# A change to a kernel

A Trainium2 kernel in raw Bass. Each change is traced through the code before it is run; then its result is given, and at the end why.

## The inputs

From the reference program:

~~~python
D_MODEL = 1024
BATCH = 1
SEQ = 256
DEPTH = 1
GRID_W = 64
CTX_LEN = 256
D_MIX = D_MODEL
CONV_CH = D_MIX // 2
CONV_WIDTH = 31
N_HEADS = 8
HEAD_DIM = (D_MIX - CONV_CH) // N_HEADS
ATTN_W = N_HEADS * HEAD_DIM
NA_ROWS = 8
NA_COLS = 16
QB_W = 16
KB_W = 32
N_EXPERTS = 16
D_EXPERT = 2048
EC_FACTOR = 2
N_MOD = 6
EPS = 1e-6
NEG_INF = -1e30
W_IN_COLS = 2 * CONV_CH + 3 * ATTN_W
DEPTH_2 = 2
CHUNK = 64
Q_BLOCK = 128
N_A_LAYERS = DEPTH_2 // 2
N_B_LAYERS = DEPTH_2 - N_A_LAYERS
NEG = -1e30
A_HEADS = 16
A_HEAD_DIM = D_MODEL // A_HEADS
IDX_HEADS = 8
IDX_DIM = 64
TOPK_MAX = 256
A_IN_COLS = A_HEADS * A_HEAD_DIM + 2 * A_HEAD_DIM + IDX_HEADS * IDX_DIM + IDX_DIM + IDX_HEADS
N_BUCKETS = 32
MAX_DISTANCE = 128
B_HEADS = 16
QK_NOPE = 64
QK_ROPE = 32
QK_DIM = QK_NOPE + QK_ROPE
V_DIM = 64
KV_LORA = 256
Q_LORA = 384
ROPE_THETA = 10000.0
D_FF = 4 * D_MODEL
_drawn_inputs = setup_inputs
def setup_inputs(seed=0):
    out = dict(first_inputs(seed))
    for name, value in second_inputs(seed + 1).items():
        if name != "x":
            out[name + "_2"] = value
    return out
def setup_inputs(seed=0):
    import zlib
    import numpy as np
    out = dict(_drawn_inputs(seed))
    spreads = {}
    factors = {'norm_mix_g': 3.491,
     'conv_b': 2.843,
     'conv_ln_g': 3.9,
     'conv_ln_b': 3.824,
     'rpb': 5.154,
     'norm_ffn_g': 2.805,
     'a_q_norm_2': 8.0,
     'a_k_norm_2': 8.0,
     'kv_norm_2': 8.0,
     'kv_lora_norm_2': 8.0,
     'k_norm_2': 8.0,
     'b_attn_norm_2': 8.0,
     'b_q_lora_norm_2': 8.0,
     'b_q_norm_2': 8.0}
    for name, (base, spread) in spreads.items():
        noise = np.random.default_rng([zlib.crc32(name.encode()), seed]).standard_normal(out[name].shape)
        drawn = base * np.exp(spread * noise) if base else spread * noise
        out[name] = jnp.asarray(drawn.astype(out[name].dtype))
    for name, factor in factors.items():
        out[name] = (out[name] * factor).astype(out[name].dtype)
    return out
~~~

## The kernel

This version passes the check below. Parts that the changes do not touch are left out, as marked.

~~~python
from contextlib import ExitStack
import numpy as np
import concourse.bass as bass
from concourse import mybir
F32 = mybir.dt.float32
F32R = mybir.dt.float32r
ALU = mybir.AluOpType
ACT = mybir.ActivationFunctionType
AX = mybir.AxisListType.X
P = 128
T = 256
NT = T // P
D = 1024
KD = D // P
# ... lines 15 to 21 left out
NA_HEADS = 8
# ... lines 23 to 37 left out
QK_NOPE, QK_ROPE, QK_DIM = 64, 32, 96
KV_LORA, Q_LORA = 256, 384
D_FF = 4 * D
SLOTS = 6
SLOT = 4096
RAW = SLOTS // 2
EARLY = SLOTS - 2
FC = 512
N_FC = D_FF // FC
C_ID, C_TRI, C_ONE, C_IOTA, C_COL, C_COS, C_SIN, C_REV, C_CHR, C_END = (
# ... lines 48 to 50 left out
V_CB, V_LG, V_LB, V_KVL, V_QL, V_AQ, V_AK, V_KN, V_QN, V_END = 72, 76, 80, 84, 86, 89, 90, 91, 92, 93
def constants():
# ... lines 53 to 76 left out
    half, exact = N_BUCKETS // 2, N_BUCKETS // 4
# ... lines 78 to 83 left out
class Banks:
    def __init__(self, full, free, chunk_used):
        self.full, self.free, self.chunk_used = full, free, chunk_used
        self.fills, self.signals, self.at, self.last, self.marks = [0] * 8, [0] * 8, {}, 7, {}
    def add(self, name, chunk=None, among=range(8)):
# ... lines 89 to 91 left out
        self.last = b
# ... lines 93 to 116 left out
        self.eng, self.sem, self.n, self.turn = eng, sem, 0, 0
# ... lines 118 to 125 left out
def two_blocks(nc, I, out, rel_scratch):
    ctx = ExitStack()
    with ctx:
# ... lines 129 to 131 left out
        def sem(name):
            if name not in sems:
                sems[name] = ctx.enter_context(nc.semaphore(name))
            return sems[name]
        REGIONS = {"ring": [SLOTS, SLOT], "xn": [NT, D], "feat": [4096], "big": [6144], "mid": [4096], "low": [4096],
# ... lines 137 to 139 left out
        ring_r, xn_r, feat_r, big_r, mid_r, low_r, prob_r = (sb(n + "_parts", [P] + w, F32R) for n, w in REGIONS.items())
        con = sb("con", [P, C_END])
        x = sb("x", [P, NT, D])
        brow = sb("brow", [P, 3, 512])
# ... lines 144 to 147 left out
        A1 = sb("A1", [P, 2, KD])
# ... lines 149 to 168 left out
        ident, tri, ones, reverse, chkmask_r = (con[:, c:c + P] for c in (C_ID, C_TRI, C_ONE, C_REV, C_CHR))
        iota, colmask = con[:, C_IOTA:C_IOTA + CAP], con[:, C_COL:C_COL + GRID_W]
# ... lines 171 to 177 left out
        bias = cut(big, 0, NT, NA_HEADS, T)
# ... lines 179 to 182 left out
        brow2 = big[:, 5632:6144]
        bias_row = [brow[:, 0, :], brow[:, 1, :], brow2]
        xnf = xn[:, :, :].rearrange("p t d -> p (t d)")
        qT1 = cut(xnf, 0, 4, T)
        kT1 = cut(mid, 0, 4, 512)
        v1 = cut(mid, 2048, 4, 512)
        browf = brow[:, :, :].rearrange("p a b -> p (a b)")
        pexp = [browf[:, 512 * i:512 * i + 512] for i in range(3)]
        pT = [cut(prob, 512 * i, 4, P) for i in range(4)]
        tmp = low[:, 1536:2048]
        G, Gw, gfin = cut(big, 4096, NT, 512), cut(big, 5120, NT, 512), cut(prob, 0, D)
        sgx, xsT, hid, hidT = low[:, 1536:2048], cut(low, 2048, KD, CAP), low[:, 2304:2816], cut(low, 2816, 4, P)
        S4, gst, ysb = low[:, 3328:3584], cut(low, 3584, NT, 4, CAP), prob[:, 1024:1536]
        affT, work16 = low[0:N_EXP, 3840:4096], prob[0:N_EXP, 1536:1792]
        hA = cut(prob, 0, KD, T)
# ... lines 198 to 209 left out
        rel2 = [browf[:, 512 * i:512 * (i + 1)] for i in range(2)]
# ... lines 211 to 216 left out
        q_squares = [cut(v, 0, NT, HEADS // 2, QK_DIM) for v in (browf, xnf)]
# ... lines 218 to 220 left out
        boT = parts(big_r, 0, KD, T)
        bo = cut(xnf, 0, NT, D)
        uT = [parts(prob_r, 0, 4, T), parts(big_r, 4096, 4, T), parts(xn_r[:, :, :].rearrange("p t d -> p (t d)"), 0, 4, T)]
        relu_sb = [browf[:, 512 * i:512 * (i + 1)] for i in range(2)]
        def cols(w, a, b):
            return w[:, a:b].rearrange("(k p) n -> p k n", p=P)
        w_mod, w_in, w_out = I["w_mod"][0], I["w_in"][0], I["w_out"][0]
        chunks = []
        def chunk(src):
            chunks.append(src)
            return len(chunks) - 1
        def mod_chunk(r, kp):
            return chunk(w_mod[2 * P * kp:2 * P * (kp + 1), 2048 * r:2048 * (r + 1)].rearrange("(k p) n -> p k n", p=P))
        mods = {(0, kp): mod_chunk(0, kp) for kp in range(4)}
        proj = {}
        for i, name in enumerate("agqkv"):
            proj[name] = chunk(cols(w_in, 512 * i, 512 * (i + 1)))
            if i:
                mods[1, i - 1] = mod_chunk(1, i - 1)
        for kp in range(4):
            mods[2, kp] = mod_chunk(2, kp)
        wo1 = [chunk(cols(w_out, 512 * n, 512 * (n + 1))) for n in range(2)]
        FIRST_EXP = len(chunks)
        PER_EXP = 12
        chunks += [None] * (PER_EXP * N_EXP)
        FIRST_SPLIT = len(chunks)
        A_CUTS = [(1024, 1536), (1536, A_COLS), (0, 512), (512, 1024)]
        pa_c = [chunk(cols(I["a_w_in_2"][0], a, b)) for a, b in A_CUTS]
        wo2 = [chunk(cols(I["a_w_o_2"][0], 512 * n, 512 * (n + 1))) for n in range(2)]
        first_mlp = [len(chunks)]
        chunks += [None] * (2 * N_FC)
        dkv_c, dq_c = chunk(cols(I["w_dkv_2"], 0, KV_LORA + QK_ROPE)), chunk(cols(I["b_w_dq_2"][0], 0, Q_LORA))
        ukv_c = chunk(cols(I["w_ukv_2"], 0, HEADS * 2 * HD))
        uq_c = [chunk(cols(I["b_w_uq_2"][0], 768 * n, 768 * (n + 1))) for n in range(2)]
        wo3 = [chunk(cols(I["b_w_o_2"][0], 512 * n, 512 * (n + 1))) for n in range(2)]
        first_mlp.append(len(chunks))
        chunks += [None] * (2 * N_FC)
        def mlp_chunk(layer, c, down):
            return first_mlp[layer] + (2 * c + 2 - (c == N_FC - 1) if down else max(2 * c - 1, 0))
        def mlp_src(layer, c, down):
            if down:
                return I["mlp_w_down_2"][layer, bass.ds(c * FC, FC), :].rearrange("(k p) n -> p k n", p=P)
            return I["mlp_w_up_2"][layer, :, bass.ds(c * FC, FC)].rearrange("(k p) n -> p k n", p=P)
        early_split = list(proj.values())
        extra = (mid, big[:, 0:SLOT], feat)
        X_MID, X_BIG, X_FEAT = range(SLOTS, SLOTS + len(extra))
        RING = (4, 5, 2, 3, 0, 1)
        FIRST_SLOTS = RING[0:4] + (X_MID, X_BIG) + RING[4:6] + (X_FEAT,) + RING[0:3]
        def ring_at(n):
            if n >= FIRST_SPLIT:
                n = FIRST_SPLIT + (n - FIRST_SPLIT) % RAW
# ... lines 272 to 278 stand in the diff
        def high_slot(n):
            return EARLY + early_split.index(n) % 2 if n < FIRST_EXP else RING[(ring_at(n) + RAW) % SLOTS]
        def place(n):
            return ring[:, slot(n), :] if slot(n) < SLOTS else extra[slot(n) - SLOTS]
        def loads(n):
            return slot_full[slot(n)], 16 * sum(1 for m in range(n + 1) if slot(m) == slot(n))
        def last_user(n, s):
            return max([m + 1 for m in range(n) if slot(m) == s or m in early_split and high_slot(m) == s], default=0)
# ... lines 287 to 290 left out
        def held_as(n, src):
            k, w = src.shape[1], src.shape[2]
            return place(n)[:, 0:k * w].rearrange("p (k n) -> p k n", k=k)
        def loaded(n, width):
            return place(n)[:, 0:width]
# ... lines 296 to 302 stand in the diff
            return SLOT if chunks[n] is None else chunks[n].shape[1] * chunks[n].shape[2]
        slot_full = [sem(f"slot_full{s}") for s in range(SLOTS + len(extra))]
        chunk_used = sem("chunk_used")
        banks = Banks([sem(f"bank_full{b}") for b in range(8)], [sem(f"bank_free{b}") for b in range(8)], chunk_used)
        def group(*names, chunk=None, among=range(8)):
            for i, name in enumerate(names):
                banks.add(name, chunk if i == len(names) - 1 else None, among)
        group("cvec", "vT")
        group("mod0", chunk=mods[0, 3])
        group("rel", "cw", *(f"xT{i}" for i in range(4)), "modT0")
        CONV = (bank[4], bank[5])
        lower = range(4)
        group("a0", "a1", chunk=proj["a"], among=lower)
        group(*(f"cT{i}" for i in range(4)), among=range(4, 8))
        group("g0", among=lower)
        group("g1", chunk=proj["g"], among=lower)
        group("mod1", among=[6], chunk=mods[1, 3])
        group("q0", "q1", chunk=proj["q"], among=lower)
        group("k0", "k1", "k2", "k3", chunk=proj["k"], among=lower)
        V_ORDER = (2, 3, 0, 1)
        group(*(f"v{i}" for i in V_ORDER), chunk=proj["v"], among=lower)
# ... lines 324 to 336 left out
        TURN1, ROW0, ROW1, CONV_TURN, TURN2, ROWS23 = 1, 3, 5, 12, 13, 15
        group("mod2", among=[7], chunk=mods[2, 3])
        attention_groups("na", N_AT, range(6), {
            TURN1: [("modT1", 6)], ROW0: [("bc0", 6)], ROW1: [("bc1", 6)], CONV_TURN: [("yc0", None), ("yc1", None)],
# ... lines 341 to 420 left out
        def drained(name):
            b, n, _, _ = banks.at[name]
            return banks.free[b], n + 1
        def bk(name):
            return bank[banks.bank(name)]
        GATE, UP, MISC, TURN = bank[0], bank[1], bank[2], bank[3]
        SUM = bank[4:8]
        def mvec(m, who, k):
            n = 2 * m + k // 4
            return modT[:, n // 4, k % 4, n % 4, who:who + 1]
# ... lines 431 to 441 left out
        block = ctx.enter_context(nc.Block())
        @block.sync
        def _(sp):
            def stream(n, src, reuse=0, turn=0):
# ... lines 446 to 456 stand in the diff
                if i < 8:
                    w = I["w_gate" if i < 4 else "w_up"][0, e, 2 * P * (i % 4):2 * P * (i % 4 + 1), :]
                else:
                    w = I["w_down"][0, e, 4 * P * (i - 8):4 * P * (i - 7), :]
                return w.rearrange("(p k) n -> p k n", p=P)
            for i in range(PER_EXP):
                if slot(FIRST_EXP + i) in (X_MID, X_BIG):
                    sp.wait_ge(*banks.filled(f"naO{N_AT - 1}"))
                if slot(FIRST_EXP + i) == X_FEAT:
                    sp.wait_ge(chunk_used, wo1[1] + 1)
                stream(FIRST_EXP + i, expert_src(0, i))
            for i in range(PER_EXP):
                stream(FIRST_EXP + PER_EXP + i, expert_src(1, i))
            with sp.Fori(2, N_EXP) as e:
                for i in range(PER_EXP):
                    stream(FIRST_EXP + 2 * PER_EXP + i, expert_src(e, i), turn=(e - 2) * PER_EXP)
            for n in range(FIRST_SPLIT, first_mlp[0]):
                stream(n, chunks[n])
            def stream_mlp(layer):
                for c, down in ((0, False), (1, False), (0, True)):
                    stream(mlp_chunk(layer, c, down), mlp_src(layer, c, down))
                with sp.Fori(0, (N_FC - 2) // 3) as b:
                    for i in range(3):
                        stream(mlp_chunk(layer, 2 + i, False), mlp_src(layer, 3 * b + 2 + i, False), turn=6 * b)
                        stream(mlp_chunk(layer, 1 + i, True), mlp_src(layer, 3 * b + 1 + i, True), turn=6 * b)
                stream(mlp_chunk(layer, N_FC - 1, True), mlp_src(layer, N_FC - 1, True))
            stream_mlp(0)
            for n in range(first_mlp[0] + 2 * N_FC, first_mlp[1]):
                stream(n, chunks[n])
            stream_mlp(1)
            for t in range(NT):
                sp.wait_ge(sem("x_out"), t + 1)
                sp.dma_start(out[0, t * P:(t + 1) * P, :], x[:, t, :]).then_inc(sem("st_out"), 16)
            sp.wait_ge(sem("st_out"), 16 * NT)
        @block.gpsimd
        def _(pool):
            pool.memset(brow[:, 0:2, :], 0.0).then_inc(sem("brow_zero"), 1)
            pool.memset(brow2, 0.0).then_inc(sem("brow_zero"), 1)
            for v, g in ((V_KN, I["k_norm_2"].rearrange("(a d) -> a d", a=1)), (V_QN, I["b_q_norm_2"])):
                pool.dma_start(v_rows[v:v + 1, 0:QK_DIM], g).then_inc(sem("ld_gains"), 16)
                pool.dma_start(v_rows[v:v + 1, QK_DIM:P], g[:, 0:P - QK_DIM]).then_inc(sem("ld_gains"), 16)
            def weights_low(n):
                width = width_of(n)
                pool.wait_ge(sem("w_high"), split_no(n) + 1)
                pool.tensor_tensor(low_part(n, width), loaded(n, width), high(n, width).bitcast(F32), ALU.subtract)\
                    .then_inc(sem("w_low_in"), 1)
            rpb = I["rpb"]
            def bias_rows(qr):
                for h in range(NA_HEADS):
                    p0 = GRID_W * (1 - qr % 2)
                    src = bass.AP(rpb.tensor, (h * RPB_R + NA_ROWS - 1 - qr) * RPB_C + NA_COLS - GRID_W,
# ... lines 508 to 524 stand in the diff
            pool.wait_ge(sem("xf"), 2 * NT)
            pool.wait_ge(sem("rel_saved"), 16)
            pool.dma_start(strips, bass.AP(rel_scratch.tensor, 0, [[1, P], [REL, HEADS], [1, 384]]))\
                .then_inc(sem("ld_strips"), 16)
            pool.memset(low[:, 3072:3840], 0.0).then_inc(sem("pad_cleared"), 1)
            def split_low(n):
                width = width_of(n) // 8
                pool.wait_ge(sem("w_high"), high_no(n) + 1)
                for part in range(8):
                    cs = slice(width * part, width * (part + 1))
                    last = pool.tensor_tensor(low_part(n, 8 * width)[:, cs], loaded(n, 8 * width)[:, cs],
                                              high(n, 8 * width)[:, cs].bitcast(F32), ALU.subtract)
# ... lines 537 to 553 left out
            def split_both(n):
                width = width_of(n) // 8
                full, count = loads(n)
                pool.wait_ge(full, count)
                pool.wait_ge(chunk_used, last_user(n, high_slot(n)))
                for part in range(8):
                    cs = slice(width * part, width * (part + 1))
                    pool.tensor_copy(high(n, 8 * width)[:, cs], loaded(n, 8 * width)[:, cs]).then_inc(sem("w_high_pool"), 1)
# ... lines 562 to 565 left out
            for rows, at, after in ((kT3, C_MK, dq_c), (qT3, C_MQ, uq_c[1])):
                pool.wait_ge(chunk_used, after + 1)
# ... lines 568 to 573 left out
        def _(act):
# ... lines 575 to 590 left out
            for v, name in ((V_AQ, "a_q_norm_2"), (V_AK, "a_k_norm_2")):
                for half in range(2):
                    act.dma_start(v_rows[v:v + 1, HD * half:HD * (half + 1)], I[name]).then_inc(sem("ld_rows"), 16)
            act.dma_start(onehot[0:N_BUCKETS, :], I["bucket_rows"]).then_inc(sem("ld_rel"), 16)
            act.dma_start(rel_tab[0:N_BUCKETS, :], I["rel_bias_2"]).then_inc(sem("ld_rel"), 16)
            act.dma_start(cw_rows[0:TAPS, :], I["conv_w"][0]).then_inc(sem("ld_cw"), 16)
            act.wait_ge(sem("brow_zero"), 2)
            b_mod = I["b_mod"][0].rearrange("(r j c) -> j r c", r=3, j=4)
            for who in range(2):
                act.dma_start(brow[who:who + 97:32, 0:2, :], b_mod[:, 0:2, :]).then_inc(sem("ld_brow"), 16)
                act.dma_start(brow2[who:who + 97:32, :], b_mod[:, 2, :]).then_inc(sem("ld_brow"), 16)
            def warm_root():
                link(act.activation(warm, eps, ACT.Sqrt))
            def rms(name, src, junk, width, ready=None, tiles=range(NT)):
                ss, rs, _ = norms[name]
                for t in tiles:
                    for w in ready(t) if ready else ():
                        act.wait_ge(*w)
                    link(act.activation(junk[:, t, 0:width], src[:, t, 0:width], ACT.Square, accum_out=ss[:, t:t + 1]))
                    act.activation(rs[:, t:t + 1], ss[:, t:t + 1], ACT.Sqrt, bias=eps, scale=1.0 / width)\
# ... lines 611 to 622 left out
            def weights_high(n, b=0, part=0, of=1, gain=None):
                width = width_of(n)
                cs = slice(width * part // of, width * (part + 1) // of)
                if part == 0:
                    full, count = loads(n)
                    act.wait_ge(full, b * (16 * 6 // RAW) + count)
                    if last_user(n, high_slot(n)):
                        act.wait_ge(chunk_used, b * 6 + last_user(n, high_slot(n)))
                if gain is None:
                    last = act.activation(high(n, width)[:, cs], loaded(n, width)[:, cs], ACT.Copy)
                else:
                    for k in range(KD):
                        last = act.activation(split_as(n, KD, width // KD)[0][:, k, :], held_as(n, chunks[n])[:, k, :], ACT.Copy,
# ... lines 636 to 641 stand in the diff
                    if who:
                        act.wait_ge(*banks.filled("cT3"))
# ... lines 644 to 654 stand in the diff
            inputs_high(0, "xT")
            act.wait_ge(sem("ld_ctx"), 16)
            rms("rc", ctxt, xn, D)
            weights_high(proj["g"])
            act.dma_start(wr[:, :, :], I["w_router"][0].rearrange("(k p) e -> p k e", p=P)).then_inc(sem("ld_wr"), 16)
            for dst, src in ((kn_bc, I["k_norm_2"].rearrange("(a d) -> a d", a=1)), (qn_bc, I["b_q_norm_2"])):
                act.dma_start(dst[:, :], src[:, QK_NOPE:].to_broadcast([P, QK_ROPE])).then_inc(sem("ld_kn"), 16)
            weights_high(proj["q"])
# ... lines 663 to 667 left out
            weights_high(proj["k"])
            for i in range(2):
                act.wait_ge(*banks.filled(f"q{i}"))
                act.activation(qT1[:, 2 * i:2 * i + 2, :].rearrange("p a (t b) -> p (a t) b", t=NT)[:, :, ::-1],
                               bk(f"q{i}")[:, :].rearrange("p (a b) -> p a b", a=4), ACT.Copy, scale=HD ** -0.5).then_inc(banks.drain_sem(f"q{i}"), 1)
            weights_high(proj["v"])
            act.wait_ge(sem("rel_saved"), 16)
            for dst, name, order in ((kT1, "k", range(4)), (v1, "v", V_ORDER)):
                for i in order:
# ... lines 677 to 679 left out
                    act.activation(dst[:, i, :], bk(f"{name}{i}")[:, :], ACT.Copy)\
                        .then_inc(banks.drain_sem(f"{name}{i}"), 1)
            def attend(pre, step, out, signal, last_exp=None):
                def exp(i):
                    _, n, heads = step(i)
                    act.wait_ge(sem(pre + "_max"), i + 1)
                    for h in range(heads):
                        last = act.activation(pexp[i % 3][:, h * n:(h + 1) * n], bk(f"{pre}S{i}")[:, h * n:(h + 1) * n],
                                              ACT.Exp, bias=at_m[:, i % 4, h:h + 1], accum_out=at_s[:, i % 4, h:h + 1])
                    last.then_inc(banks.drain_sem(f"{pre}S{i}"), 1)
                def output(i):
                    dst, src = out(i)
                    act.wait_ge(*banks.filled(f"{pre}O{i}"))
                    act.activation(dst, src, ACT.Copy).then_inc(signal(i), 1)
                exp(0)
                for i in range(N_AT):
# ... lines 696 to 702 left out
                    act.activation(pT[i % 4][:, 0:n, :], bk(f"{pre}T{i}")[:, 0:n * P].rearrange("p (a b) -> p a b", a=n),
                                   ACT.Copy).then_inc(banks.drain_sem(f"{pre}T{i}"), 1)
# ... lines 705 to 707 left out
            def attend_pairs(pre, parts_out, between=None, scale=None):
# ... lines 709 to 716 left out
                def high_out(j):
                    rows, tokens = pair_rows(j)
                    act.wait_ge(*banks.filled(f"{pre}X{j}"))
                    act.activation(parts_out[0][:, rows, tokens],
                                   bk(f"{pre}X{j}")[:, 0:T].rearrange("p (a b) -> p a b", a=2), ACT.Copy).then_inc(sem(pre + "_hi"), 1)
                exp(0)
                for i in range(N_AT):
# ... lines 724 to 727 left out
                    act.activation(pT[i % 4][:, 0:n, :], bk(f"{pre}T{i}")[:, 0:n * P].rearrange("p (a b) -> p a b", a=n),
                                   ACT.Copy).then_inc(banks.drain_sem(f"{pre}T{i}"), 1)
# ... lines 730 to 739 left out
            for i in range(2):
                act.wait_ge(*banks.filled(f"yT{i}"))
                for m in (2 * i, 2 * i + 1):
                    last = act.activation(mixT[:, m, :], bk(f"yT{i}")[:, (m % 2) * T:(m % 2 + 1) * T], ACT.Silu,
                                          bias=vT[:, V_LB + m:V_LB + m + 1], scale=vT[:, V_LG + m:V_LG + m + 1])
                last.then_inc(banks.drain_sem(f"yT{i}"), 1)
            def parts_high(name, dst, n=4, v=None):
                for i in range(n):
# ... lines 748 to 751 left out
                    else:
                        for k in (2 * i, 2 * i + 1):
                            last = act.activation(dst[0][:, k, :], bk(f"{name}{i}")[:, (k % 2) * T:(k % 2 + 1) * T], ACT.Copy,
                                                  scale=vT[:, v + k:v + k + 1])
                    last.then_inc(sem("hi_out"), 1)
            def mlp_units(layer):
                n0 = 2 * N_FC * layer
                def units(c, turn=0):
                    for half in range(2):
                        if half == 0:
                            act.wait_ge(sem("ml_up"), turn + (N_FC * layer + c + 1))
                        else:
                            act.wait_ge(chunk_used, 2 * turn + (mlp_chunk(layer, c, False) + 1))
# ... lines 765 to 785 left out
            with act.Fori(0, N_EXP) as e:
                act.wait_ge(chunk_used, e * PER_EXP + FIRST_EXP + 4)
# ... lines 788 to 802 left out
            act.wait_ge(*loads(pa_c[0]))
            act.wait_ge(chunk_used, last_user(pa_c[0], high_slot(pa_c[0])))
            for half in range(2):
                cs = slice(SLOT // 2 * half, SLOT // 2 * (half + 1))
                act.activation(high(pa_c[0], SLOT)[:, cs], loaded(pa_c[0], SLOT)[:, cs], ACT.Copy)\
                    .then_inc(sem("w_high" if half else "pa_high"), 1)
            parts_high("hT", hA2, v=V_A)
            weights_high(pa_c[1])
            act.activation(rs, ss, ACT.Sqrt, bias=eps, scale=1.0 / D).then_inc(sem("rf_root"), 1)
            weights_high(pa_c[2])
            def project_out(i):
                a, b = A_CUTS[i]
                act.wait_ge(*banks.filled(f"pa{i}1"))
                act.activation(pa[:, 1, a:b], bk(f"pa{i}1")[:, 0:b - a], ACT.Copy).then_inc(banks.drain_sem(f"pa{i}1"), 1)
# ... lines 817 to 827 left out
            def query_root(i):
                act.wait_ge(sem("q_ss"), i - 1)
                n = NT * HEADS // 2
                cs = slice(n * (i - 2), n * (i - 1))
                act.activation(hs[1][:, cs], hs[0][:, cs], ACT.Sqrt, bias=eps, scale=1.0 / HD).then_inc(sem("q_root"), 1)
# ... lines 833 to 835 left out
            act.activation(mask_r, ident, ACT.Copy, scale=NEG).then_inc(sem("mask_r"), 1)
            weights_high(pa_c[3])
            act.wait_ge(*banks.filled("kiT"))
            act.activation(kiT, bk("kiT")[:, :].rearrange("p (a b) -> p a b", a=2), ACT.Copy).then_inc(banks.drain_sem("kiT"), 1)
# ... lines 840 to 851 left out
            def queries_out(pair):
                for i in pair:
                    act.wait_ge(*banks.filled(f"q2T{i}"))
                    act.activation(qT2[:, 2 * i:2 * i + 2, :], bk(f"q2T{i}")[:, :].rearrange("p (a b) -> p a b", a=2), ACT.Copy,
                                   scale=vT[:, V_AQ:V_AQ + 1]).then_inc(banks.drain_sem(f"q2T{i}"), 1)
# ... lines 857 to 876 left out
            def latents_high(name, dst, v, k0, nk):
                act.wait_ge(*banks.filled(name))
                for k in range(nk):
                    last = act.activation(dst[0][:, k0 + k, :], bk(name)[:, k * T:(k + 1) * T], ACT.Copy,
                                          scale=vT[:, v + k0 + k:v + k0 + k + 1])
# ... lines 882 to 901 left out
            for n in range(4):
                act.wait_ge(*banks.filled(f"ukv1{n}"))
                act.activation(kv[:, 1, 4 * n:4 * n + 4, :], bk(f"ukv1{n}")[:, :].rearrange("p (a b) -> p a b", a=4),
                               ACT.Copy).then_inc(banks.drain_sem(f"ukv1{n}"), 1)
# ... lines 906 to 920 left out
            def heads_out(name, dst, v, pairs):
                for i in pairs:
                    act.wait_ge(*banks.filled(f"{name}{i}"))
                    act.activation(dst[0:QK_DIM, 2 * i:2 * i + 2, :],
                                   bk(f"{name}{i}")[0:QK_DIM, :].rearrange("p (a b) -> p a b", a=2), ACT.Copy,
                                   scale=vT[0:QK_DIM, v:v + 1]).then_inc(banks.drain_sem(f"{name}{i}"), 1)
            heads_out("k3T", kT3, V_KN, range(4))
            act.wait_ge(sem("q3_ss"), 2)
            act.activation(qs[1], qs[0], ACT.Sqrt, bias=eps, scale=1.0 / QK_DIM).then_inc(sem("q3_root"), 1)
# ... lines 930 to 943 left out
        def _(pe):
# ... lines 945 to 947 left out
            def used(ins):
                ins.then_inc(chunk_used, 1)
            def end(ins, name):
                ins.then_inc(chunk_used if banks.at[name][3] is not None else banks.fill_sem(name), 1)
            def turn_tokens(src, name, n=4, order=ident, ready=None):
# ... lines 953 to 963 left out
            def token_major(name, hT, w, n0, width):
                banks.wait_free(pe, name)
                for k in range(w.shape[1]):
                    last = pe.matmul(bk(name)[:, 0:width], hT[:, k, n0:n0 + P], w[:, k, 0:width],
                                     start=(k == 0), stop=(k == w.shape[1] - 1))
                end(last, name)
            def need_split(n, turn=0):
                if n < FIRST_EXP:
                    pe.wait_ge(sem("w_low_in"), split_no(n) + 1)
                elif n in pool_split:
                    pe.wait_ge(sem("w_low_pool"), pool_split.index(n) + 1)
                else:
                    pe.wait_ge(sem("w_low"), n - FIRST_SPLIT + 1 + turn - sum(m < n for m in pool_split))
# ... lines 977 to 980 left out
            def token_major_split(name, hT, w, n0, width, turned=None, ready=None):
                banks.wait_free(pe, name)
                nk = w[0].shape[1]
                for k in range(nk):
                    if turned and k % 2 == 0:
                        pe.wait_ge(*drained(f"{turned}{k // 2}"))
                    if ready:
                        ready(k)
# ... lines 989 to 995 stand in the diff
                n = mods[r, kp]
                need(n)
                if kp == 0:
                    banks.wait_free(pe, f"mod{r}")
                for kk in range(2):
                    k = 2 * kp + kk
# ... lines 1002 to 1005 left out
            def mod_turn(r):
                pe.wait_ge(*drained(f"mod{r}"))
                banks.wait_free(pe, f"modT{r}")
                for c in range(4):
                    last = pe.transpose(bk(f"modT{r}")[:, c * P:(c + 1) * P], modrow[r][:, c * P:(c + 1) * P], ident)
# ... lines 1011 to 1016 left out
            end(pe.transpose(bk("vT")[:, 0:V_END], v_rows[0:V_END, :], ident[0:V_END, 0:V_END]), "vT")
# ... lines 1018 to 1022 left out
            for m in range(4):
                last = pe.transpose(bk("cw")[:, m * P:m * P + TAPS], cw_rows[0:TAPS, m * P:(m + 1) * P],
                                    ident[0:TAPS, 0:TAPS])
            end(last, "cw")
# ... lines 1027 to 1041 stand in the diff
                    if i % 2 == 1:
                        end(last, g)
            for name in "agqkv":
                if name == "k":
                    pe.wait_ge(*drained("cT3"))
                if name != "v":
                    feature_major(name, proj[name], hx if name == "k" else hx[0:1])
                else:
                    need_split(proj["v"])
                    for i in V_ORDER:
                        token_major_split(f"v{i}", hx[i // 2], split_as(proj["v"], KD, 512), (i % 2) * P, 512)
                if name == "a":
                    turn_tokens(ctxt, "cT", ready="rc_xn")
                else:
                    mod_products(1, "gqkv".index(name))
# ... lines 1057 to 1062 left out
            def conv_turn():
                pe.wait_ge(sem("conv_tap"), 4 * TAPS)
                for t in range(NT):
                    banks.wait_free(pe, f"yc{t}")
                    for m in range(4):
                        last = pe.transpose(bk(f"yc{t}")[:, m * P:(m + 1) * P], acc[:, m, t * P:(t + 1) * P], ident)
# ... lines 1069 to 1095 left out
            def attend_pairs(pre, scores, outputs, token_out, order, between=None):
# ... lines 1097 to 1110 left out
                for i in range(N_AT + 2):
                    if i + 2 < N_AT:
                        score_group(i + 2)
                    if i < N_AT:
# ... lines 1115 to 1117 left out
                        for b in range(2 * n // P):
                            last = pe.transpose(bk(f"{pre}T{i}")[:, b * P:(b + 1) * P], pexp[i % 3][:, b * P:(b + 1) * P], ident)
# ... lines 1120 to 1126 left out
                                last = pe.matmul(bk(f"{pre}O{i - 1}")[:, HD * h:HD * (h + 1)], pT[(i - 1) % 4][:, h * nb + b, :],
                                                 outputs(i - 1, h, b), start=(b == 0), stop=(b == nb - 1))
                        end(last, f"{pre}O{i - 1}")
                    if i >= 3 and i % 2:
# ... lines 1131 to 1136 stand in the diff
            pe.wait_ge(*drained("q1"))
            pe.wait_ge(*drained("k3"))
            pe.wait_ge(*drained("v3"))
            def na_outputs(i):
# ... lines 1141 to 1144 left out
            def na_between(i):
                if i == TURN1:
# ... lines 1147 to 1462 left out
        def _(dve):
# ... lines 1464 to 1489 left out
            def weights_low(n, turn=0, part=0, of=1):
                width = width_of(n)
                cs = slice(width * part // of, width * (part + 1) // of)
                if part == 0:
                    dve.wait_ge(sem("w_high"), high_no(n) + 1 + turn)
                last = dve.tensor_tensor(low_part(n, width)[:, cs], loaded(n, width)[:, cs], high(n, width)[:, cs].bitcast(F32),
                                         ALU.subtract)
                if part == of - 1:
                    last.then_inc(sem("w_low"), 1)
# ... lines 1499 to 1512 left out
            def mod_row(r):
                dve.wait_ge(*banks.filled(f"mod{r}"))
                dve.wait_ge(sem("ld_brow"), 64)
                dve.tensor_tensor(modrow[r], bk(f"mod{r}")[:, :], bias_row[r], ALU.add)\
                    .then_inc(banks.drain_sem(f"mod{r}"), 1)
# ... lines 1518 to 1521 left out
            def scale_vector(dst, m, who, v):
                for j in range(2):
                    n = 2 * m + j
                    last = dve.scalar_tensor_tensor(out=dst[:, 4 * j:4 * j + 4], in0=modT[:, n // 4, :, n % 4, who], scalar=1.0,
                                                    in1=vT[:, v + 4 * j:v + 4 * j + 4], op0=ALU.add, op1=ALU.mult)
                return last
            dve.wait_ge(*banks.filled("rel"))
# ... lines 1529 to 1534 stand in the diff
            for who in range(2):
                for j in range(2):
                    dve.scalar_tensor_tensor(out=A1[:, who, 4 * j:4 * j + 4], in0=turned[:, :, 2 + j, who], scalar=1.0,
                                             in1=vT[:, V_MIX + 4 * j:V_MIX + 4 * j + 4], op0=ALU.add, op1=ALU.mult)\
                        .then_inc(sem("A1"), 1)
            dve.wait_ge(sem("A1"), 4)
            mod_columns(0)
            dve.wait_ge(*drained("modT0"))
            for who, name in enumerate(("xT", "cT")):
# ... lines 1544 to 1553 stand in the diff
                if who == 0:
                    for t in range(NT):
                        normed("rc", ctxt, ctxt, D, t).then_inc(sem("rc_xn"), 1)
            dve.wait_ge(sem("pad_zero"), 1)
# ... lines 1558 to 1566 left out
            def conv(i):
# ... lines 1568 to 1570 left out
                def tap(b, j, out):
                    m = 2 * i + b
                    dve.wait_ge(sem("conv_tap"), n0 + 2 * j + (b - 1))
                    dve.scalar_tensor_tensor(out=out, in0=vpad[:, m, bass.ds(j, T)], scalar=cw[:, m, bass.ds(j, 1)],
                                             in1=run[b], op0=ALU.mult, op1=ALU.add).then_inc(sem("conv_tap"), 1)
                for b in range(2):
                    m = 2 * i + b
                    dve.tensor_scalar(run[b], vpad[:, m, 0:T], cw[:, m, 0:1], vT[:, V_CB + m:V_CB + m + 1],
                                      ALU.mult, ALU.add).then_inc(sem("conv_tap"), 1)
# ... lines 1580 to 1582 left out
                for b in range(2):
                    tap(b, TAPS - 1, acc[:, 2 * i + b, :])
            gated(0)
            gated(1)
# ... lines 1587 to 1593 stand in the diff
                dst = g1bc[:, 512 * i:512 * (i + 1)] if i < 2 else g2y[rows, :]
                dve.tensor_copy(dst, bk(f"bc{i}")[rows, :]).then_inc(banks.drain_sem(f"bc{i}"), 1)
            def conv_moments():
                for t in range(NT):
# ... lines 1598 to 1602 left out
                last.then_inc(sem("ln_var"), 1)
            def conv_normed():
                dve.wait_ge(sem("ln_sd"), 1)
                link(dve.reciprocal(ln_r, ln_sd))
# ... lines 1607 to 1612 stand in the diff
                last = dve.tensor_tensor(v, v, colmask.unsqueeze(1).to_broadcast([P, 32, GRID_W]), ALU.add)
            link(last)
            def attend(pre, step, add_biases, out=None, between=None):
                def maxima(i):
# ... lines 1617 to 1621 left out
                def probabilities(i):
# ... lines 1623 to 1626 left out
                    for h in range(heads):
                        p = pexp[i % 3][:, h * n:(h + 1) * n]
                        last = dve.tensor_scalar(p, p, r[:, h:h + 1], None, ALU.mult)
                    last.then_inc(sem(pre + "_probs"), 1)
                def low_outputs(i):
                    dve.wait_ge(sem(pre + "_hi"), i + 1)
                    hi, src = out(i, 0)
                    dve.tensor_tensor(out(i, 1)[0], src, hi.bitcast(F32), ALU.subtract).then_inc(banks.drain_sem(f"{pre}O{i}"), 1)
# ... lines 1635 to 1646 left out
            def attend_pairs(pre, add_biases, token_out, parts_out, between=None, scales=None):
# ... lines 1648 to 1665 left out
                def low_out(j):
                    rows, tokens = pair_rows(j)
                    dve.wait_ge(sem(pre + "_hi"), j + 1)
                    dve.tensor_tensor(parts_out[1][:, rows, tokens], split(bk(f"{pre}X{j}")[:, 0:T], 2),
                                      parts_out[0][:, rows, tokens].bitcast(F32), ALU.subtract)\
# ... lines 1671 to 1680 left out
                        between(i)
                output(N_AT - 1)
                low_out(6)
                low_out(7)
# ... lines 1685 to 1690 stand in the diff
                    broadcast_row(0)
                if i == ROW1 + 1:
                    broadcast_row(1)
                if i == MODS_AT[3] + 1:
                    mod_row(2)
# ... lines 1696 to 1711 left out
            for t in range(NT):
                for n in range(2):
# ... lines 1714 to 1718 left out
                    last = dve.tensor_tensor(xs, xs, tmp, ALU.add)
# ... lines 1720 to 1769 left out
            with dve.Fori(0, N_EXP) as e:
# ... lines 1771 to 1780 left out
                dve.wait_ge(chunk_used, e * PER_EXP + FIRST_EXP + 8)
# ... lines 1782 to 1784 left out
                dve.wait_ge(chunk_used, e * PER_EXP + FIRST_EXP + 12)
# ... lines 1786 to 1790 left out
            for t in range(NT):
                for d in range(2):
                    cs = slice(512 * d, 512 * d + 512)
                    dve.wait_ge(sem("rf_halves"), 2 * t + d + 1)
                    dve.tensor_tensor(x[:, t, cs], SUM[2 * t + d][:, :], gfin[:, cs], ALU.mult).then_inc(sem("xf"), 1)
# ... lines 1796 to 1802 left out
            def first_low(half):
                cs = slice(SLOT // 2 * half, SLOT // 2 * (half + 1))
                dve.wait_ge(*((sem("w_high"), split_no(pa_c[0]) + 1) if half else (sem("pa_high"), 1)))
# ... lines 1806 to 1824 left out
            def key_norm():
# ... lines 1826 to 1828 left out
                dve.tensor_reduce(hs[0][:, 0:NT], split(k2, NT), AX, ALU.add).then_inc(sem("qk_ss"), 1)
# ... lines 1830 to 1834 left out
            def query_sums(i):
                n = NT * HEADS // 2
                cs = slice(n * (i - 2), n * (i - 1))
# ... lines 1838 to 1841 left out
            def query_scale(i):
                n = NT * HEADS // 2
                cs = slice(n * (i - 2), n * (i - 1))
                dve.wait_ge(sem("q_root"), i - 1)
                dve.reciprocal(hs[2][:, cs], hs[1][:, cs]).then_inc(sem("q_scale"), 1)
# ... lines 1847 to 1919 left out
            def gained_low(n, gain, ks):
                if ks[0] == 0:
                    dve.wait_ge(sem("w_high"), high_no(n) + 1)
# ... lines 1923 to 1928 left out
            def mlp(layer, done, norm=None):
                parts_low(f"m{layer}T", hA2, v=V_MLP + KD * layer)
                def units(c, blocks=0):
                    for half in range(2):
# ... lines 1933 to 1937 left out
                        dve.tensor_tensor(lo, r, hi.bitcast(F32), ALU.subtract).then_inc(sem("ml_unit"), 1)
# ... lines 1939 to 1956 left out
                for t in range(NT):
                    if t == 0:
                        dve.wait_ge(sem("ml_tile0"), layer + 1)
                    else:
                        dve.wait_ge(chunk_used, mlp_chunk(layer, N_FC - 1, True) + 1)
# ... lines 1962 to 1975 left out
            def latents_out(name, dst, width, tiles=range(NT)):
                for t in tiles:
                    dve.wait_ge(*banks.filled(f"{name}{t}"))
                    dve.tensor_copy(dst[:, t, :], bk(f"{name}{t}")[:, 0:width]).then_inc(banks.drain_sem(f"{name}{t}"), 1)
# ... lines 1980 to 2045 left out
            def query_turn(part):
                if part:
                    dve.wait_ge(sem("q3"), 1)
                qr = Q3[:, :, hn * part:hn * part + hn, QK_NOPE:]
# ... lines 2050 to 2055 left out
                dve.tensor_tensor(qr, qr, rot, ALU.add).then_inc(sem("q3"), 1)
# ... lines 2057 to 2103 left out
~~~

## The check

Each version is built for the chip and then run in the instruction-level simulator with its race detector on. The run must end, and the outputs must be finite and agree with the reference within bounds. A version can fail by a data race, a semaphore race, a deadlock, NaN or inf, wrong values, a read of memory that it has not written, or a refusal by the build. The simulator fills memory that was never written with NaN and refuses most reads of bytes that still belong to an earlier tile.

## Change 1, to the kernel above

~~~diff
--- before.py
+++ after.py
@@ -272,7 +272,7 @@
             return n - FIRST_EXP - len(extra)
         def slot(n):
             if n < FIRST_EXP:
-                return X_BIG if n == proj["k"] else (n - (n > proj["k"])) % EARLY
+                return X_BIG if n == proj["g"] else (n - (n > proj["g"])) % EARLY
             if n < FIRST_EXP + PER_EXP:
                 return FIRST_SLOTS[n - FIRST_EXP]
             return RING[ring_at(n) % SLOTS]
@@ -296,7 +296,9 @@
         def high(n, width):
             return ring_r[:, high_slot(n), 0:width]
         def low_part(n, width):
-            return big_r[:, 0:width] if n == proj["k"] else ring_r[:, slot(n), 0:width]
+            return big_r[:, 0:width] if n == proj["g"] else ring_r[:, slot(n), 0:width]
+        def half_of(v, half):
+            return v[:, SLOT // 2 * half:SLOT // 2 * (half + 1)]
         def split_as(n, k, width):
             return tuple(v(n, k * width).rearrange("p (k n) -> p k n", k=k) for v in (high, low_part))
         def width_of(n):
@@ -446,11 +448,18 @@
                 if last_user(n, slot(n)):
                     sp.wait_ge(chunk_used, last_user(n, slot(n)) + turn)
                 sp.dma_start(held_as(n, src), src).then_inc(slot_full[slot(n)], 16)
-            sp.dma_start(con[:, :], I["constants"][:, 0:C_END]).then_inc(sem("ld_con"), 16)
+            sp.dma_start(ident, I["constants"][:, C_ID:C_ID + P]).then_inc(sem("ld_ident"), 16)
             sp.dma_start(x[:, :, :], I["x"][0].rearrange("(t p) d -> p t d", p=P)).then_inc(sem("ld_x"), 16)
-            for n in range(proj["a"] + 1):
-                stream(n, chunks[n])
+            for kp in range(3):
+                stream(mods[0, kp], chunks[mods[0, kp]])
+            n = proj["a"]
+            a_rows = [held_as(n, chunks[n])[:, 4 * half:4 * half + 4, :] for half in range(2)]
+            sp.wait_ge(chunk_used, last_user(n, slot(n)))
+            sp.dma_start(a_rows[0], chunks[n][:, 0:4, :]).then_inc(sem("a_first"), 16)
+            stream(mods[0, 3], chunks[mods[0, 3]])
+            sp.dma_start(a_rows[1], chunks[n][:, 4:8, :]).then_inc(slot_full[slot(n)], 16)
             sp.dma_start(ctxt, I["ctx"][0].rearrange("(t p) d -> p t d", p=P)).then_inc(sem("ld_ctx"), 16)
+            sp.dma_start(con[:, C_TRI:C_END], I["constants"][:, C_TRI:C_END]).then_inc(sem("ld_con"), 16)
             for n in range(proj["a"] + 1, FIRST_EXP):
                 stream(n, chunks[n])
             def expert_src(e, i):
@@ -508,17 +517,20 @@
                                   [[1, GRID_W], [RPB_C, T // GRID_W], [1, GRID_W]])
                     dst = bias[p0:p0 + GRID_W, qr // 2, h, :].rearrange("p (r c) -> p r c", c=GRID_W)
                     pool.dma_start(dst, src).then_inc(sem("ld_bias"), 16)
-            for half in range(2):
-                cs = slice(SLOT // 2 * half, SLOT // 2 * (half + 1))
-                pool.wait_ge(sem("w_high" if half else "a_high"), 1)
-                last = pool.tensor_tensor(low_part(proj["a"], SLOT)[:, cs], loaded(proj["a"], SLOT)[:, cs],
-                                          high(proj["a"], SLOT)[:, cs].bitcast(F32), ALU.subtract)
-            last.then_inc(sem("w_low_in"), 1)
-            for name in "gqkv":
+            def a_parts(half):
+                return [half_of(v(proj["a"], SLOT), half) for v in (low_part, loaded, high)]
+            pool.wait_ge(sem("w_high"), 1)
+            low_a, raw_a, high_a = a_parts(1)
+            pool.tensor_tensor(low_a, raw_a, high_a.bitcast(F32), ALU.subtract).then_inc(sem("w_low_in"), 1)
+            for name in "gq":
                 weights_low(proj[name])
-            pool.wait_ge(chunk_used, proj["k"] + 1)
-            for qr in range(4):
-                bias_rows(qr)
+            pool.wait_ge(chunk_used, proj["g"] + 1)
+            bias_rows(0)
+            bias_rows(1)
+            weights_low(proj["k"])
+            bias_rows(2)
+            bias_rows(3)
+            weights_low(proj["v"])
             pool.wait_ge(*banks.filled("lg"))
             gf = I["norm_final_g"].rearrange("(a d) -> a d", a=1)
             pool.dma_start(gfin, gf.to_broadcast([P, D])).then_inc(sem("ld_gfin"), 16)
@@ -636,6 +648,7 @@
                                               scale=vT[:, gain + k:gain + k + 1])
                 if part == of - 1:
                     last.then_inc(sem("w_high"), 1)
+            IN_PLACE = 3
             def inputs_high(who, name):
                 for i in range(4):
                     act.wait_ge(*banks.filled(f"{name}{i}"))
@@ -644,11 +657,14 @@
                     for k in (2 * i, 2 * i + 1):
                         last = act.activation(hx[who][0][:, k, :], bk(f"{name}{i}")[:, (k % 2) * T:(k % 2 + 1) * T], ACT.Identity,
                                               bias=mvec(0, who, k), scale=A1[:, who, k:k + 1])
+                    if who == 0 and i == IN_PLACE:
+                        for k in (2 * i, 2 * i + 1):
+                            h = bk(f"{name}{i}")[:, (k % 2) * T:(k % 2 + 1) * T]
+                            last = act.activation(h, h, ACT.Identity, bias=mvec(0, who, k), scale=A1[:, who, k:k + 1])
                     last.then_inc(sem("hx_hi"), 1)
-            act.wait_ge(*loads(proj["a"]))
             for half in range(2):
-                cs = slice(SLOT // 2 * half, SLOT // 2 * (half + 1))
-                act.activation(high(proj["a"], SLOT)[:, cs], loaded(proj["a"], SLOT)[:, cs], ACT.Copy)\
+                act.wait_ge(*(loads(proj["a"]) if half else (sem("a_first"), 16)))
+                act.activation(half_of(high(proj["a"], SLOT), half), half_of(loaded(proj["a"], SLOT), half), ACT.Copy)\
                     .then_inc(sem("w_high" if half else "a_high"), 1)
             act.wait_ge(sem("A1"), 4)
             act.wait_ge(*drained("modT0"))
@@ -989,7 +1005,7 @@
                     last = split_product(bk(name)[:, 0:width], [h[:, k, n0:n0 + P] for h in hT],
                                          [v[:, k, 0:width] for v in w], k == 0, k == nk - 1)
                 end(last, name)
-            pe.wait_ge(sem("ld_con"), 16)
+            pe.wait_ge(sem("ld_ident"), 16)
             pe.wait_ge(sem("ld_c"), 32)
             end(pe.transpose(bk("cvec")[:, 0:2 * KD], v_rows[0:2 * KD, :], ident[0:2 * KD, 0:2 * KD]), "cvec")
             def mod_products(r, kp):
@@ -1027,15 +1043,22 @@
             turn_tokens(xn, "xT", ready="rx_xn")
             mod_products(0, 3)
             mod_turn(0)
-            pe.wait_ge(*drained("xT3"))
             def feature_major(name, n, inputs):
-                need_split(n)
+                if name != "a":
+                    need_split(n)
                 tiles = [(m, h) for m in range(4) for h in inputs]
                 for i, (m, h) in enumerate(tiles):
                     g = f"{name}{i // 2}"
                     if i % 2 == 0:
                         banks.wait_free(pe, g)
                     for k in range(KD):
+                        if name == "a" and i == 0:
+                            if k == 0:
+                                pe.wait_ge(sem("a_low"), 1)
+                            if k == KD // 2:
+                                need_split(n)
+                            if k % 2 == 0:
+                                pe.wait_ge(*drained(f"xT{k // 2}"))
                         last = split_product(bk(g)[:, (i % 2) * T:(i % 2 + 1) * T],
                                              [w[:, k, m * P:(m + 1) * P] for w in split_as(n, KD, 512)],
                                              [v[:, k, :] for v in h], k == 0, k == KD - 1)
@@ -1131,6 +1154,7 @@
                         turn_out((i - 3) // 2)
                     if between:
                         between(i)
+            pe.wait_ge(sem("ld_con"), 16)
             def na_scores(i, _):
                 h, p0 = i % 8, HD * (i % 2)
                 return qT1[p0:p0 + HD, h // 2, (i // 8) * P:(i // 8 + 1) * P], kT1[p0:p0 + HD, h // 2, :]
@@ -1529,6 +1553,9 @@
             dve.tensor_copy(rel_rows[0:HEADS, :], bk("rel")[0:HEADS, 0:REL]).then_inc(banks.drain_sem("rel"), 1)
             dve.wait_ge(*banks.filled("cw"))
             dve.tensor_copy(cw[:, :, :], split(bk("cw")[:, :], 4)[:, :, 0:TAPS]).then_inc(banks.drain_sem("cw"), 1)
+            dve.wait_ge(sem("a_high"), 1)
+            low_a, raw_a, high_a = (half_of(v(proj["a"], SLOT), 0) for v in (low_part, loaded, high))
+            dve.tensor_tensor(low_a, raw_a, high_a.bitcast(F32), ALU.subtract).then_inc(sem("a_low"), 1)
             mod_row(0)
             dve.wait_ge(*banks.filled("modT0"))
             turned = bk("modT0")[:, :].rearrange("p (c j g) -> p c j g", c=4, j=4)
@@ -1544,10 +1571,11 @@
                 for i in range(4):
                     dve.wait_ge(sem("hx_hi"), 4 * who + i + 1)
                     h = bk(f"{name}{i}")
-                    for k in (2 * i, 2 * i + 1):
-                        cs = slice((k % 2) * T, (k % 2 + 1) * T)
-                        last = dve.tensor_scalar(h[:, cs], h[:, cs], A1[:, who, k:k + 1], mvec(0, who, k), ALU.mult, ALU.add)
-                    link(last)
+                    if who or i < 3:
+                        for k in (2 * i, 2 * i + 1):
+                            cs = slice((k % 2) * T, (k % 2 + 1) * T)
+                            last = dve.tensor_scalar(h[:, cs], h[:, cs], A1[:, who, k:k + 1], mvec(0, who, k), ALU.mult, ALU.add)
+                        link(last)
                     dve.tensor_tensor(hx[who][1][:, 2 * i:2 * i + 2, :], split(h[:, :], 2),
                                       hx[who][0][:, 2 * i:2 * i + 2, :].bitcast(F32), ALU.subtract)\
                         .then_inc(banks.drain_sem(f"{name}{i}"), 1)
@@ -1587,7 +1615,6 @@
             conv(0)
             conv(1)
             dve.wait_ge(sem("conv_tap"), 4 * TAPS)
-            mod_row(1)
             def broadcast_row(i):
                 dve.wait_ge(*banks.filled(f"bc{i}"))
                 rows = slice(0, P) if i < 2 else slice(64 * (i - 2), 64 * (i - 1))
@@ -1607,6 +1634,7 @@
                 for t in range(NT):
                     dve.tensor_scalar(ytm[:, t, :], bk(f"yc{t}")[:, :], ln_mv[:, 2 * t:2 * t + 1], ln_r[:, t:t + 1],
                                       ALU.subtract, ALU.mult).then_inc(banks.drain_sem(f"yc{t}"), 1)
+            dve.wait_ge(sem("ld_con"), 16)
             dve.wait_ge(sem("ld_bias"), 16 * NA_HEADS * T // GRID_W)
             for t in range(NT):
                 v = bias[:, t, :, :].rearrange("p h (r c) -> p (h r) c", c=GRID_W)
@@ -1685,6 +1713,8 @@
             def na_bias(i, s):
                 link(dve.tensor_tensor(s[:, 0, 0:T], s[:, 0, 0:T], bias[:, i // 8, i % 8, :], ALU.add))
             def na_between(i):
+                if i == TURN1 - 1:
+                    mod_row(1)
                 if i == TURN1 + 1:
                     mod_columns(1)
                 if i == ROW0 + 1:
~~~

### Trace

1. Hunks in order.
 - `slot`/`low_part`: X_BIG and `big_r[:, 0:4096]` pass from k to g. `half_of` is new.
 - sync: `con` is split into `ld_ident` and a late `ld_con`. Chunk a loads in halves (`a_first`, `slot_full[0]`).
 - gpsimd: only half 1 of a is subtracted. `bias_rows` now follows g.
 - scalar: xT3 is scaled in place in PSUM. The high part of a is taken by halves.
 - tensor: the first wait is on `ld_ident`; waits on `a_low` and `drained("xT…")` stand inside tile 0 of a. `ld_con` is waited for before the na attention.
 - vector: low half 0 of a, the xT3 skip, `mod_row(1)` moved from after the convolution into `na_between(0)`, and a wait on `ld_con` before `colmask`.

2. Slots. The chunk numbers are mods[0,*]=0..3, a=4, g=5, mods[1,0]=6, q=7, mods[1,1]=8, k=9, mods[1,2]=10, v=11, mods[1,3]=12, mods[2,*]=13..16, wo1=17,18. With `(n - (n > proj["g"])) % EARLY`: a→0, g→X_BIG, 6→1, q→2, 8→3, k→0, 10→1, v→2, 12→3, 13→0, 18→1. Does k overwrite a too early? `last_user(9, 0)` is 5, so the DMA waits for a's use. Chunk 13 waits for 10, which is k's use. High slots alternate 4,5,4,5,4 as before. The ring closes.

3. Big. g is loaded without a slot wait, because `last_user(5, X_BIG)` is 0. `brow2` at 5632 is outside 0:4096. Whether another early view lies in 0:4096 is decided in lines left out. `bias_rows(0)` waits for `chunk_used` at `proj["g"] + 1` = 6, so PE has read g's low part by then. The later expert chunk in X_BIG still waits for the last naO. Nothing printed fails here.

4. Halves of a. Sync waits for `chunk_used` >= 1, sends k rows 0..3 (columns 0..2047) to `a_first`, then mods[0,3], then rows 4..7 to `slot_full[0]`. That semaphore reaches 16 for mods[0,0] and 32 for a, and `loads(proj["a"])` asks for 32. ScalarE copies half 0 after `a_first` = 16 and signals `a_high`. VectorE subtracts and signals `a_low`. Half 1 goes `w_high` = 1, Pool, `w_low_in` = 1. PE waits for `a_low` at k=0 and `need_split` at k=4, and 4*512 = 2048 matches the boundary. Tiles 1 to 3 come later on PE. No count is off.

5. Is hx ready? In tile 0, k=0,2,4,6 wait for xT0..xT3 to be drained, and each drain is VectorE's write of the low part after `hx_hi`. Both parts of columns k and k+1 are covered.

6. xT3 in place. ScalarE writes the two high columns from the bank, then rewrites the bank with fp32 `Identity`. ScalarE may write 4-byte data to PSUM. The last activation signals `hx_hi`, VectorE waits for 4 and then subtracts. The context pass (`who` = 1) keeps the old branch. The arithmetic is the same affine, so values agree.

7. Constants. `ld_ident` covers the transposes. Attention on PE waits for `ld_con` = 16, and VectorE waits for it before `colmask`. One DMA raises each semaphore. Users in left-out lines before those waits cannot be read. The printed `turn_tokens` calls use `order=ident`.

8. Pool order: a, g, q, then bias 0 and 1, k, bias 2 and 3, v. `w_low_in` counts 1..5 stay in the order of use. k's high part needs only `last_user(9, 5)` = 6. The wait for `chunk_used` = 6 needs g's products, whose low part Pool has already given. No cycle appears.

9. `mod_row(1)` reads `bk("mod1")` and `bias_row[1]` and writes `modrow[1]`. mod1 sits in bank 6 and attention uses `range(6)`, so the bank stays its own until modT1 at TURN1 = 1. PE's turn there waits for `drained("mod1")`, and VectorE supplies it at TURN1 - 1 = 0, one step earlier. No cycle is visible.

10. What of the SBUF operand? `bias_row = [brow[:, 0, :], brow[:, 1, :], brow2]`, and `pexp = [browf[:, 512 * i:512 * i + 512] ...]` over the same `brow`. So `bias_row[1]` and `pexp[1]` are the same bytes, columns 512..1023. Formerly `mod_row(1)` ran before VectorE entered attention, so every `na_max` increment followed the read. Row 2, read during attention, lives in `brow2`, outside pexp. Now the row 1 read lies inside attention.

11. Who writes `pexp[1]`? The printed `exp(i)` waits for `sem(pre + "_max")` at i+1 and writes `pexp[i % 3]`. PE's `attend` transposes from `pexp[i % 3]`, so group 1 uses that slice here too. ScalarE calls `exp(0)` before its loop, and PE scores group i+2 in step i, so the pipeline runs ahead. On VectorE `between(i)` stands at the end of step i. The exact place of `maxima(1)` is in lines left out. With one step of lookahead it precedes `between(0)`, `na_max` is already 2, and ScalarE may write `pexp[1]` while VectorE has yet to read `bias_row[1]`. ScalarE waits for nothing that follows `mod_row(1)` in the printed lines. Only a `maxima(1)` issued after `between(0)` would order the pair.

12. Could PE order them? `mod_turn(1)` waits for the drain of mod1, but it comes in PE step 1. Group 1 is scored before step 0 ends, so `exp(1)` does not depend on it. PSUM banks do not delay it either, since S1 uses its own bank among six.

13. Weighing. The slot exchange, the halved load of a, the in-place scaling and the split constants close on printed lines. The moved `mod_row(1)` leaves its bias row in bytes that `exp(1)` writes, and the printed lines show no ordering between the VectorE read and the ScalarE write. The remaining doubt is the unseen placement of `maxima(1)` and the unseen users of big. The forecast is a data race on `brow[:, 1, :]`.

Verdict before the run: it fails with a data race (chance of passing: 24 in 100).

### Result

The version failed with a data race.

~~~text
RaceCondition: Single-core race (core 0)
READ(brow) without proper synchronization with prior op WRITE(brow) which is Activation instruction #75, but this READ is only synchronized with Activation instructions through #74.
Prior Instruction I-706 : ACT Activation wait:S[na_max]>=2 out=[dt.float32@brow_set+512:[[1536, 128], [1, 512]], dt.float32@st_set+422:[[564, 128], [1, 1]]] in=[dt.float32@bank1_set:[[512, 128], [1, 512]], dt.float32@st_set+414:[[564, 128], [1, 1]], 1, 0] func=ActivationFunctionType.Exp  update:S[bank_free1]++1
Current Instruction I-6227 : DVE TensorTensor wait:S[ld_brow]>=64 out=[dt.float32@big_set+4608:[[6144, 128], [1, 512]]] in=[dt.float32@bank6_set:[[512, 128], [1, 512]], dt.float32@brow_set+512:[[1536, 128], [1, 512]]] op=AluOpType.add  update:S[bank_free6]++1
  F
~~~

## Trying a fix

Steps 10 and 11 found it: Activation #75, I-706, is `exp(1)` writing `pexp[1]` at `brow_set+512` after `na_max` reaches 2; I-6227 is the late `mod_row(1)` reading `bias_row[1]` there. The read must precede VectorE's attention; placed after masking, later `na_max` increments cover it.

~~~diff
--- before.py
+++ after.py
@@ -1641,4 +1641,5 @@
                 last = dve.tensor_tensor(v, v, colmask.unsqueeze(1).to_broadcast([P, 32, GRID_W]), ALU.add)
             link(last)
+            mod_row(1)
             def attend(pre, step, add_biases, out=None, between=None):
                 def maxima(i):
@@ -1714,6 +1715,4 @@
                 link(dve.tensor_tensor(s[:, 0, 0:T], s[:, 0, 0:T], bias[:, i // 8, i % 8, :], ALU.add))
             def na_between(i):
-                if i == TURN1 - 1:
-                    mod_row(1)
                 if i == TURN1 + 1:
                     mod_columns(1)
~~~

The row 1 read now precedes every VectorE `na_max` increment, so `exp(1)` follows it. PE issues the mod1 products before attention, so `filled("mod1")` needs nothing from attention, and the drain count of bank 6 is unchanged. Row 0 is read earlier and row 2 lies in `brow2`. The remaining risk is a second fault later on, such as an unseen reader of the late constants or of `big`; a pass is likely. Chance of passing: 84 in 100.

The patched version passed the check.

The patch cures the fault by order on VectorE; the pass is the simulator's, as the patched version was not run on a chip. It gives up the move of `mod_row(1)` into attention, and the call now also follows the `ld_con` and `ld_bias` waits. "The read must precede VectorE's attention" is too strong: it need only precede the `na_max` increment that releases `exp(1)`. The change's other hunks were not tested singly.

## Why change 1 failed

The deciding rule, from the Trainium skill's architecture overview: engines run independently and only semaphores order them. Before the change, `mod_row(1)` stood after the convolution wait, so the read was ahead of each `na_max` increment on VectorE's in-order queue. A chip could add exponentials in place of the `b_mod` row (not run).

The trace in hindsight. The forecast was right. Steps 10 and 11 decided it and hold. Step 11 rested on the left-out place of `maxima(1)`; the failed run settles that its increment came before the moved read. Step 12's separate bank agrees with the message. Step 3's doubt about unseen users of `big` and step 7's about unseen readers of the constants are settled only as far as the patched version's pass reaches. No second fault appeared.

To carry over. When a read is moved later, list every view cut from the same buffer. Check that each write by another engine that must follow the read waits, directly or through a chain of waits, for at least one signal given after the read. In a pipelined loop, count the lookahead.
